# A change to a kernel

A Trainium2 kernel in raw Bass. Each change is traced through the code before it is run; then its result is given, and at the end why.

## The inputs

From the reference program:

~~~python
D_MODEL = 2048
BATCH = 1
SEQ = 256
DEPTH = 1
DEC_BATCH = 8
DEC_SEQ = 4
PAST_LEN = 2048
PAGE_SIZE = 128
D_MIX = D_MODEL
D_MLSTM = D_MIX // 2
N_HEADS = 4
HEAD_DIM = D_MLSTM // N_HEADS
D_CONV = D_MIX - D_MLSTM
CONV_WIDTH = 31
D_FF = 5632
CHUNK = 64
EPS = 1e-6
FFN_RES = 0.5
D_IN = 4 * D_MLSTM + 2 * D_CONV + 2 * N_HEADS
kernel_name = "hymba_mlstm_conformerconv_macaron_step"
_drawn_inputs = setup_inputs
def setup_inputs(seed: int = 0) -> dict:
    key = jax.random.key(seed)
    ks = iter(jax.random.split(key, 40))
    nrm = lambda shape, s: jax.random.normal(next(ks), shape, jnp.float32) * s
    gain = lambda shape: 1.0 + nrm(shape, 0.05)
    Lr = DEPTH
    b_f = jnp.broadcast_to(jnp.linspace(3.0, 6.0, N_HEADS, dtype=jnp.float32), (Lr, N_HEADS)) + nrm((Lr, N_HEADS), 0.01)
    return {
        "x_prompt": nrm((BATCH, SEQ, D_MODEL), 1.0),
        "x_sample": nrm((DEC_BATCH, DEC_SEQ, D_MODEL), 1.0),
        "state_mlstm_C": nrm((Lr, DEC_BATCH, N_HEADS, HEAD_DIM, HEAD_DIM), 0.1),
        "state_mlstm_n": nrm((Lr, DEC_BATCH, N_HEADS, HEAD_DIM), 0.1),
        "state_mlstm_m": nrm((Lr, DEC_BATCH, N_HEADS), 1.0),
        "state_conv": nrm((Lr, DEC_BATCH, CONV_WIDTH - 1, D_CONV), 0.5),
        "g_ffn1_pre": gain((Lr, D_MODEL)),
        "w_ffn1_gate": nrm((Lr, D_MODEL, D_FF), D_MODEL ** -0.5),
        "w_ffn1_up": nrm((Lr, D_MODEL, D_FF), D_MODEL ** -0.5),
        "w_ffn1_down": nrm((Lr, D_FF, D_MODEL), D_FF ** -0.5),
        "g_ffn1_post": gain((Lr, D_MODEL)),
        "g_mix_pre": gain((Lr, D_MODEL)),
        "w_in": nrm((Lr, D_MODEL, D_IN), D_MODEL ** -0.5),
        "b_igate": nrm((Lr, N_HEADS), 0.1),
        "b_fgate": b_f,
        "w_dw": nrm((Lr, CONV_WIDTH, D_CONV), CONV_WIDTH ** -0.5),
        "b_dw": nrm((Lr, D_CONV), 0.02),
        "g_conv_ln": gain((Lr, D_CONV)),
        "b_conv_ln": nrm((Lr, D_CONV), 0.02),
        "w_out": nrm((Lr, D_MIX, D_MODEL), D_MIX ** -0.5),
        "g_mix_post": gain((Lr, D_MODEL)),
        "g_ffn2_pre": gain((Lr, D_MODEL)),
        "w_ffn2_gate": nrm((Lr, D_MODEL, D_FF), D_MODEL ** -0.5),
        "w_ffn2_up": nrm((Lr, D_MODEL, D_FF), D_MODEL ** -0.5),
        "w_ffn2_down": nrm((Lr, D_FF, D_MODEL), D_FF ** -0.5),
        "g_ffn2_post": gain((Lr, D_MODEL)),
    }
def setup_inputs(seed=0):
    import zlib
    import numpy as np
    out = dict(_drawn_inputs(seed))
    spreads = {}
    factors = {'b_dw': 3.473, 'b_conv_ln': 7.614, 'g_ffn2_post': 3.455}
    for name, (base, spread) in spreads.items():
        noise = np.random.default_rng([zlib.crc32(name.encode()), seed]).standard_normal(out[name].shape)
        drawn = base * np.exp(spread * noise) if base else spread * noise
        out[name] = __import__('jax').numpy.asarray(drawn.astype(out[name].dtype))
    for name, factor in factors.items():
        out[name] = (out[name] * factor).astype(out[name].dtype)
    return out
~~~

## The kernel

This version passes the check below. Parts that the changes do not touch are left out, as marked.

~~~python
from contextlib import ExitStack
import concourse.bass as bass
import concourse.mybir as mybir
import numpy as np
F32 = mybir.dt.float32
F32R = mybir.dt.float32r
ALU = mybir.AluOpType
ACT = mybir.ActivationFunctionType
AX_X = mybir.AxisListType.X
P = 128
D_MODEL = 2048
D_FF = 5632
SEQ = 256
NB, NT = 8, 4
NS = NB * NT
TOK = SEQ + NS
H, DH = 4, 256
DC = DH // P
# ... lines 19 to 23 left out
XC = D_MODEL // P
CC = D_CONV // P
CH = 8
# ... lines 27 to 39 left out
LAST_BANK = 5
# ... lines 41 to 46 left out
EARLY_P, EARLY_T = FFN_PIECES, FFN_TILES
HEAD_P, HEAD_T = EARLY_P + XC // CH, EARLY_T + 1
OUT_P, OUT_T = EARLY_P + H * HEAD_TILES * XC // CH, EARLY_T + H * HEAD_TILES
# ... lines 50 to 57 left out
R_BM, R_EM, R_WI, R_GK, ROWS = 0, TOK, 2 * TOK, 2 * TOK + NS, 3 * TOK + NS
PADT = 1 + SEQ + NB * (1 + NT)
# ... lines 60 to 68 left out
GATE_M = 32
TAP_PAIRS = (4, 3, 3, 4)
TAPS_FROM = (13, 10, 10, 10)
LATE = (2, 0, 0, 3)
QUERY_AT = ((16, 4), (14, 1), (14, 1), (16, 1))
ATTEND_AT = ((17, 5), (15, 5), (15, 5), (17, 5))
# ... lines 75 to 80 stand in the diff
        for n, kind in enumerate(("a0", "b0", "a1", "b1")):
            if (h, kind) != EARLY:
# ... lines 83 to 105 left out
class Chain:
    def __init__(self, eng, sem):
        self.eng, self.sem, self.base, self.k, self.i, self.per = eng, sem, 0, 0, None, 0
    def link(self, ins):
        ins.then_inc(self.sem, 1)
        self.k += 1
        self.eng.wait_ge(self.sem, at(self.base + self.k, self.per, self.i))
    def enter(self, i, per):
        self.base, self.k, self.i, self.per = self.base + self.k, 0, i, per
    def leave(self, times):
        assert self.k == self.per, (self.k, self.per)
        self.base, self.k, self.i, self.per = self.base + self.per * times, 0, None, 0
def hybrid_layer_kernel(nc, stream, x_in, vecs, gate_w, gate_vec, c_in, n_in, conv_in,
                        y_out, cp_out, np_out, cs_out, ns_out, m_out, conv_out):
    with ExitStack() as ctx:
        def sb(name, shape, dt=F32):
            return ctx.enter_context(nc.sbuf_tensor(name, shape, dt))
        def sem(name):
            return ctx.enter_context(nc.semaphore(name))
# ... lines 125 to 131 left out
        ident = sb("ident", [P, P])
# ... lines 133 to 142 left out
        arena = [-(-nc.sbuf_base // 32) * 32]
        pad_bytes = -(-4 * PADT // 32) * 32
        def place(name, shape, dt=F32, where=None):
            t = nc.alloc_sbuf_tensor_at(name, shape, dt, offset=where if where is not None else arena[0])
            if where is None:
                arena[0] += -(-4 * int(np.prod(shape[1:])) // 32) * 32
            return t
        xl_at = arena[0]
        xl = place("xl", [P, XC, TOK], F32R)
        row_copy = nc.dram_tensor("row_copy", [H, ROWS], F32, kind="Internal").ap()
# ... lines 153 to 160 left out
        arena[0] = mix_at
        mh = place("mh", [P, D_MLSTM // P, TOK], F32R)
        ml = place("ml", [P, D_MLSTM // P, TOK], F32R)
        qkvo = place("qkvo", [P, 4, DC, TOK])
        yc = place("yc", [P, CC, TOK])
        c_at = arena[0]
        C = place("C", [P, NB, DC, DH])
        lfb = place("lfb", [H, PADT], F32, c_at)
        lfm = place("lfm", [H, PADT], F32, c_at + pad_bytes)
        igp = place("igp", [H, PADT], F32, c_at + 2 * pad_bytes)
# ... lines 171 to 173 left out
        bc = place("bc", [P, 2, ROWS])
        vtok = place("vtok", [P, 2, DH])
        k4 = place("k4", [P, DH], F32R)
        v4 = place("v4", [P, DH], F32R)
        vs = place("vs", [P, DH])
        wt = place("wt", [P, SEQ + P + NS])
        st = place("st", [P, SEQ + P + NS])
        col = place("col", [P, 6, H])
        qw = place("qw", [P, DC, 2, NS])
        assert arena[0] <= y_end, (arena, y_end)
        arena[0] = y_end
        gt = place("gt", [H, 5, TOK], F32, arena[0])
        vm_at = arena[0]
# ... lines 187 to 193 stand in the diff
        upad = place("upad", [P, 2, UP_W])
        prod_at = arena[0]
# ... lines 196 to 202 stand in the diff
        n0 = place("n0", [P, H, DC, NB])
        nns = place("nns", [P, H, DC, NB])
# ... lines 205 to 211 stand in the diff
        sel = place("sel", [P, NS + H])
        gv = place("gv", [H, 2 + NB])
        mout = place("mout", [H, 1 + NB])
# ... lines 215 to 221 stand in the diff
        bank = [psum[:, i, :] for i in range(8)]
# ... lines 223 to 246 left out
        dve_chain, pool_chain = sem("dve_chain"), sem("pool_chain")
        pads_ready, gf_ready, az_ready, e_ready, ln_ready = (sem("pads_ready"), sem("gf_ready"), sem("az_ready"),
                                                             sem("e_ready"), sem("ln_ready"))
        args_ready, rows_ready, m_ready = sem("args_ready"), sem("rows_ready"), sem("m_ready")
        rows_stored, bc_landed = sem("rows_stored"), [sem(f"bc_landed{n}") for n in range(2)]
# ... lines 252 to 256 left out
        tr_done, dec_hi, dec_lo, vm_ready, tr_evicted = (sem("tr_done"), sem("dec_hi"), sem("dec_lo"),
                                                         sem("vm_ready"), sem("tr_evicted"))
        kv4_ready = sem("kv4_ready")
        qw_ready, den_ready = sem("qw_ready"), sem("den_ready")
        qc_done, qc_evicted, cu_done, cu_evicted = (sem("qc_done"), sem("qc_evicted"), sem("cu_done"),
                                                    sem("cu_evicted"))
# ... lines 263 to 274 left out
        old_first, y_second, x_first, x_second = (sem("old_first"), sem("y_second"), sem("x_first"),
# ... lines 276 to 281 stand in the diff
        turned, late_turned = sem("turned"), sem("late_turned")
# ... lines 283 to 286 left out
        def padded(row, k):
            if k == 0:
                return row[:, 1:1 + SEQ]
            return row[:, 1 + SEQ:PADT].rearrange("h (b t) -> h b t", b=NB)[:, :, 1:1 + NT]
        def resets(row):
            return row[:, 1 + SEQ:PADT].rearrange("h (b t) -> h b t", b=NB)[:, :, 0:1]
        def compact(row, k):
# ... lines 294 to 301 stand in the diff
        def conv_b(h, j):
# ... lines 303 to 362 left out
        def _(pe):
# ... lines 364 to 530 left out
            def to_token_major(h):
# ... lines 532 to 535 left out
                for j, src in enumerate((2, 1)):
                    for c in range(DC):
                        mm = pe.transpose(bank[7][:, (2 * j + c) * P:(2 * j + c + 1) * P],
# ... lines 539 to 542 left out
                for t in range(2):
                    for c in range(DC):
                        mm = pe.transpose(bank[5][:, (2 * t + c) * P:(2 * t + c + 1) * P],
                                          qkvo[:, 2, c, t * P:(t + 1) * P], ident[:, :])
                mm.then_inc(tr_done, 1)
            def scores(h):
                pe.wait_ge(tile_evicted, tile_of(h, "q1") + 1)
                pe.wait_ge(dec_lo, h + 1)
# ... lines 551 to 555 left out
                for c in range(DC):
                    mm = pe.matmul(bank[7][:, SEQ + P:SEQ + P + NS], kv4[:, 0, c, :], q[:, c, SEQ:TOK],
                                   start=(c == 0), stop=(c == DC - 1))
                mm.then_inc(sc_done, 1)
            def query_memory(h):
# ... lines 561 to 564 left out
                    pe.wait_ge(ln_t, CC)
                for r in range(NB // Q_GROUP):
# ... lines 567 to 573 stand in the diff
            def denominators(h):
                pe.wait_ge(st_ready, h + 1)
                pe.wait_ge(sums_ready, h + 1)
                out = bank[7]
                pe.matmul(out[:, 0:P], ones[:, :], st[:, 0:P], start=True, stop=False, skip_group_check=True)
                pe.matmul(out[:, P:TOK], ones[:, :], scr[:, 4, P:TOK], start=False, stop=True, skip_group_check=True)\
                    .then_inc(num_done, 1)
            def attend(h):
                pe.wait_ge(tr_evicted, h + 1)
                pe.wait_ge(sums_ready, h + 1)
                pe.wait_ge(qc_evicted, h + 1)
                for e in range(DC):
                    out = bank[5 + e]
                    cols = slice(e * P, (e + 1) * P)
                    pe.matmul(out[:, 0:SEQ], vtok[:, 0, cols], st[:, 0:SEQ], start=True, stop=False,
                              skip_group_check=True)
                    pe.matmul(out[:, P:SEQ], vtok[:, 1, cols], st[:, SEQ:SEQ + P], start=False, stop=True,
# ... lines 591 to 607 stand in the diff
                else:
                    pe.wait_ge(late_turned, h)
                for t in range(2):
                    for c in range(DC):
                        mm = pe.transpose(bank[6][:, (2 * t + c) * P:(2 * t + c + 1) * P],
                                          late_kv[:, h, 2 + c, t * P:(t + 1) * P], ident[:, :])
                mm.then_inc(turned, 1)
            def prompt_memory(h):
# ... lines 616 to 621 left out
                for c in range(DC):
                    for t in range(2):
                        mm = pe.matmul(out[:, c * DH:(c + 1) * DH], late_kv[:, h, 2 + t, c * P:(c + 1) * P],
                                       late_kv[:, h, t, :], start=(t == 0), stop=(t == 1))
                mm.then_inc(late_done, 1)
            def ln_mean():
                pe.wait_ge(ysum_added, 2 * H)
                pe.matmul(bank[4][:, 0:TOK], ones[:, :], ysum[:, :], start=True, stop=True).then_inc(ln_sum, 1)
# ... lines 630 to 636 stand in the diff
                    if (h, k, j) == (0, 6, 2):
                        token_columns()
# ... lines 639 to 644 left out
                    if (k, j) == ((14, 5) if h else (15, 1)):
# ... lines 646 to 654 stand in the diff
                    gate_sums()
# ... lines 656 to 660 left out
            for p in range(MIX_FROM, MIX):
# ... lines 662 to 667 left out
                for j in range(CH):
                    k = p % 2 * CH + j
                    last = multiply(T, g, j, k, xh, xl, k == 0, k == XC - 1)
                    if j == CH - 1:
                        last.then_inc(piece_done, 1)
# ... lines 673 to 681 left out
            for n in range(4 * early):
# ... lines 683 to 689 left out
                last = multiply(OUT_T + q, OUT_P + p, j, k, mh, ml, k == 0, False)
# ... lines 691 to 738 left out
        def _(act):
# ... lines 740 to 854 left out
            def down_body(g, T, tiles, n, per, i, half, sq_from, d0, norm_at):
                t = 0
                for p in range(per):
                    split_hi(g + p + LOOK, per, i)
                    if (p + 1) * CH >= (t + 1) * n:
                        if half == 1:
# ... lines 861 to 865 left out
                            if c < XC - 1:
                                act.wait_ge(tile_evicted, T + t + 1)
                                src = y[:, c, :]
                            else:
                                act.wait_ge(piece_done, g + per)
                                src = bank[LAST_BANK][:, 0:TOK]
                            act.wait_ge(ssq_added, SQ_BUFS + sq_from + c - 1)
                            if c < XC - 1:
                                act.activation(sq[:, c % 2, :], src, ACT.Square).then_inc(sq_ready, 1)
# ... lines 875 to 879 left out
                            elif c == XC - 1:
                                act.activation(y[:, c, :], src, ACT.Copy).then_inc(tile_evicted, 1)
# ... lines 882 to 889 left out
            def gate_logs():
# ... lines 891 to 893 left out
                act.activation(g_e, g_az, ACT.Exp, scale=-1.0).then_inc(e_ready, 1)
                act.wait_ge(e_ready, 1)
                act.activation(bank[4][0:H, 0:TOK], g_e, ACT.Ln, bias=ones[0:H, 0:1]).then_inc(ln_ready, 1)
            def gate_rows():
                act.wait_ge(args_ready, 1)
                for k in range(2):
# ... lines 900 to 911 stand in the diff
                    act.activation(scr[:, 2:4, :], scr[:, 5:7, :], ACT.Sigmoid).then_inc(sigb_ready, 2)
# ... lines 913 to 924 left out
            def spread_rows(h):
                act.dma_start(bc[:, h % 2, :], row_copy[h:h + 1, :].broadcast_to([P, ROWS])).then_inc(bc_landed[h % 2], 16)
            def head_part(h, k):
                if k == 6 and h:
                    act.wait_ge(cs_stored, 16 * h)
                    act.dma_start(C[:, :, :, :], c_in[h]).then_inc(c_landed, 16)
                if h >= 2 and k == 0:
                    act.wait_ge(cu_evicted, NB * (h - 1))
# ... lines 933 to 939 stand in the diff
                    if h == 0:
# ... lines 941 to 945 left out
                    act.activation(wt[:, 0:SEQ], bc[:, h % 2, R_BM:R_BM + SEQ], ACT.Exp, bias=col[:, 0, h:h + 1])
                    act.activation(wt[:, SEQ:SEQ + P], bc[:, h % 2, R_BM + P:R_BM + SEQ], ACT.Exp, bias=col[:, 2, h:h + 1])
                    act.wait_ge(cap_added, h + 1)
                    act.activation(wt[:, SEQ + P:SEQ + P + NS], wt[:, SEQ + P:SEQ + P + NS], ACT.Exp,
                                   bias=col[:, 4, h:h + 1]).then_inc(w_exp, 1)
# ... lines 951 to 958 stand in the diff
                    if h:
                        act.wait_ge(cu_done, NB * h)
                    act.wait_ge(turn_ready, 2)
# ... lines 962 to 969 stand in the diff
                        act.wait_ge(late_stored, 32 * h)
                    act.activation(vtok[:, :, :].rearrange("p t e -> p (t e)"), bank[5][:, :], ACT.Copy)\
                       .then_inc(tr_evicted, 1)
                if k == 12:
                    act.wait_ge(tr_evicted, h + 1)
# ... lines 975 to 985 stand in the diff
                    act.dma_start(cs_out[h], C[:, :, :, :]).then_inc(cs_stored, 16)
            def gate_part(h, o):
                if o in (2, 4):
# ... lines 989 to 994 left out
                    act.activation(qkvo[:, 3, e, :], scr[:, 3, :], ACT.Sigmoid).then_inc(osig_ready, 1)
                if o in ((7, 7) if h == H - 1 else (5, 7)):
                    for e in (0, 1) if h == H - 1 else ((o - 5) // 2,):
                        act.wait_ge(hm_ready, 2 * h + e + 1)
                        act.activation(mh[:, h * DC + e, :], bank[5 + e][:, 0:TOK], ACT.Copy).then_inc(hm_hi, 1)
# ... lines 1000 to 1095 left out
        def _(dve):
# ... lines 1097 to 1244 left out
            def down_body(g, T, tiles, n, per, i, half, d0):
                t = 0
                for p in range(per):
                    split_lo(g + p + LOOK, per, i)
                    if (p + 1) * CH >= (t + 1) * n:
# ... lines 1250 to 1259 left out
                        else:
                            ins = dve.tensor_tensor(out, src, out, ALU.add)
                        ins.then_inc(tile_evicted, 1)
            def evict(p):
# ... lines 1264 to 1266 left out
                src = bank[tile_bank(T)][:, 0:TOK]
                dve.wait_ge(piece_done, HEAD_P + p)
                if kind[0] == "a":
                    if h:
                        dve.wait_ge(u_ready, 2 if (h, j) == (1, 1) else 2 * h + j)
                    ins = dve.tensor_tensor(conv_a(h, j), src, rstd[:, :], ALU.mult)
                elif kind[0] == "b":
                    if h:
                        dve.wait_ge(sigb_ready, 2 * h + j)
                    ins = dve.tensor_tensor(conv_b(h, j), src, rstd[:, :], ALU.mult)
                elif kind[0] == "k":
                    ins = dve.scalar_tensor_tensor(out=qkvo[:, 1, j, :], in0=src, scalar=DH ** -0.5, in1=rstd[:, :],
                                                   op0=ALU.mult, op1=ALU.mult)
                elif kind[0] == "v":
                    ins = dve.tensor_tensor(qkvo[:, 2, j, :], src, rstd[:, :], ALU.mult)
                elif kind[0] == "q":
                    ins = dve.tensor_tensor(qkvo[:, 0, j, :], src, rstd[:, :], ALU.mult)
                else:
                    if 2 * h + j:
                        dve.wait_ge(osig_ready, 2 * h + j)
                    ins = dve.tensor_tensor(scr[:, 3, :], src, rstd[:, :], ALU.mult)
# ... lines 1288 to 1297 left out
            dve.wait_ge(pads_ready, 2)
            dve.tensor_copy(resets(igp), m0)
            dve.wait_ge(consts_ready, 1)
            dve.wait_ge(sel_zero, 1)
            for n in range(2):
# ... lines 1303 to 1309 stand in the diff
            dve.wait_ge(piece_done, HEAD_P + MIX_FROM)
            gates, raw_f, raw_i = bank[7], bank[4][0:H, 0:TOK], bank[7][0:H, 0:TOK]
            log_f, b_run = bank[4][0:H, 0:TOK], bank[tile_bank(EARLY_T)][0:H, 0:PADT]
            bm_dec = bank[4][0:H, 0:NS].rearrange("h (b t) -> h b t", b=NB)
            dve.wait_ge(gates_done, 1)
            link(dve.tensor_tensor(raw_f, gates[NS:NS + H, 0:TOK], rstd[NS:NS + H, :], ALU.mult))
            dve.tensor_scalar(g_f, raw_f, gv[:, 1:2], None, ALU.add).then_inc(gf_ready, 1)
            link(dve.tensor_tensor(raw_i, raw_i, rstd[0:H, :], ALU.mult))
            for k in range(2):
                last = dve.tensor_scalar(padded(igp, k), compact(raw_i, k), gv[:, 0:1], None, ALU.add)
            last.then_inc(gates_read, 1)
# ... lines 1321 to 1325 left out
            for row in (lfm, lfb):
                for k in range(2):
                    last = dve.scalar_tensor_tensor(out=padded(row, k), in0=compact(g_f, k), scalar=0.0,
                                                    in1=compact(log_f, k), op0=ALU.min, op1=ALU.subtract)
            link(last)
            dve.wait_ge(tile_evicted, EARLY_T + 1)
            dve.tensor_tensor_scan(b_run, one[:, :], lfb[:, :], 0.0, ALU.mult, ALU.add)
            link(dve.tensor_tensor_scan(mrun[:, :], lfm[:, :], igp[:, :], 0.0, ALU.add, ALU.max))
            for k in range(2):
# ... lines 1335 to 1346 stand in the diff
            dve.tensor_copy(mout[:, 0:1], mrun[:, SEQ:SEQ + 1])
# ... lines 1348 to 1357 stand in the diff
                acc = bank[4][:, j * SEQ:(j + 1) * SEQ]
# ... lines 1359 to 1362 left out
                else:
                    dve.wait_ge(tap_chain, n - 1)
                    ins = dve.scalar_tensor_tensor(out=out, in0=up_prompt(j, SEQ, k), scalar=w, in1=acc,
                                                   op0=ALU.mult, op1=ALU.add)
                ins.then_inc(tap_chain, 1)
            def conv_decode(h):
                for j in range(2):
# ... lines 1370 to 1377 left out
                    dve.tensor_reduce(y_dec, prod[:, :, :, :], AX_X, ALU.add).then_inc(red_ready, 1)
# ... lines 1379 to 1384 left out
            def conv_part(h, c):
                if c == TAPS_FROM[h]:
                    dve.wait_ge(u_ready, 2 * h + 2)
                    dve.wait_ge(args_ready, 1)
                    if h:
                        dve.wait_ge(cu_evicted, NB * h)
                first = TAP_PAIRS[h] * (c - TAPS_FROM[h])
                if 0 <= first < TAPS:
                    for k in range(first, min(first + TAP_PAIRS[h], TAPS)):
# ... lines 1394 to 1397 left out
            def head_part(h, k):
                late = LATE[h] > 0
                if k == 7 and h == 0:
                    dve.wait_ge(colT_done, 1)
# ... lines 1402 to 1431 stand in the diff
                    dve.wait_ge(sc_done, h + 1)
# ... lines 1433 to 1436 left out
                    n = SEQ + P
                    dve.tensor_tensor(st[:, 0:n], bank[7][:, 0:n], wt[:, 0:n], ALU.mult)
# ... lines 1439 to 1446 stand in the diff
                       .then_inc(sums_ready, 1)
                if k == (16 if late else 15):
                    dve.wait_ge(qc_done, h + 1)
                    dve.wait_ge(turn_ready, 2)
                    dve.scalar_tensor_tensor(out=qct[:, :], in0=bank[4][:, 0:DH], scalar=turn[:, 0:1], in1=vs[:, :],
                                             op0=ALU.mult, op1=ALU.add).then_inc(qc_evicted, 1)
# ... lines 1453 to 1456 left out
                if k == 15:
                    dve.wait_ge(num_done, 3 * h + 1)
                    den = bank[7][:, 0:TOK]
                    link(dve.scalar_tensor_tensor(out=scr[:, 4, :], in0=den, scalar=-1.0,
                                                  in1=bc[:, h % 2, R_EM:R_EM + TOK], op0=ALU.mult, op1=ALU.max))
                    dve.tensor_tensor(scr[:, 4, :], den, scr[:, 4, :], ALU.max).then_inc(den_ready, 1)
# ... lines 1463 to 1471 stand in the diff
                                             op1=ALU.add).then_inc(cu_evicted, 1)
                if k == 22 and late:
                    new_normaliser(h)
            def new_normaliser(h):
                dve.wait_ge(kg_ready, h + 1)
                dve.tensor_reduce(nnp[:, h, :], scr[:, 5:7, 0:SEQ], AX_X, ALU.add)
                g_st = bc[:, h % 2, R_WI:R_GK].rearrange("p (b t) -> p b t", b=NB)[:, :, NT - 1:NT]
                for c in range(DC):
                    dve.tensor_tensor(ntmp[:, c, :], n0[:, h, c, :], g_st.rearrange("p b t -> p (b t)"), ALU.mult)
                link(dve.tensor_reduce(nred[:, :, :].rearrange("p c b -> p (c b)"),
                                       scr[:, 5:7, SEQ:TOK].rearrange("p c (b t) -> p c b t", b=NB), AX_X, ALU.add))
                dve.tensor_tensor(nns[:, h, :, :], ntmp[:, :, :], nred[:, :, :], ALU.add).then_inc(nn_ready, 1)
            def gate_part(h, o):
                late = h == H - 1
                if o in ((6,) if late else (4, 6)):
                    for e in (0, 1) if late else (o // 2 - 2,):
# ... lines 1488 to 1490 left out
                        dve.tensor_tensor(head, head, qkvo[:, 3, e, :], ALU.mult).then_inc(hm_ready, 1)
                if o in ((7,) if late else (6, 8)):
                    for e in (0, 1) if late else (o // 2 - 3,):
                        dve.wait_ge(hm_hi, 2 * h + e + 1)
                        dve.tensor_tensor(ml[:, h * DC + e, :], bank[5 + e][:, 0:TOK],
                                          mh[:, h * DC + e, :].bitcast(F32), ALU.subtract).then_inc(mix_ready, 1)
# ... lines 1497 to 1575 left out
        def _(pool):
# ... lines 1577 to 1642 left out
            pool.wait_ge(pool_chain, 1)
            pool.affine_select(out=ident[:, :], in_=ident[:, :], compare_op=ALU.not_equal, fill=1.0, base=0,
                               pattern=[[-1, P]], channel_multiplier=1).then_inc(consts_ready, 1)
# ... lines 1646 to 1655 left out
            pool.dma_start(n0[:, :, :, :], n_in).then_inc(small_landed, 16)
            pool.memset(lfb[:, :], 0.0)
            pool.memset(lfm[:, :], -3.0e38)
            pool.memset(igp[:, :], 0.0)
            pool.memset(mask4[:, :, :], 1.0)
            pool.memset(one[:, :], 1.0).then_inc(pads_ready, 1)
            pool.wait_ge(pads_ready, 1)
            pool.memset(resets(one), 0.0)
            pool.memset(one[:, 0:1], 0.0)
# ... lines 1665 to 1689 stand in the diff
                for j in ((0, 1) if c == 11 else ()) if h == 0 else {7 if h == 1 else 5: (0,), 9: (1,)}.get(c, ()):
# ... lines 1691 to 1695 left out
                    a, sig = qkvo[:, 3, 0, :] if (h, f"a{j}") == EARLY else conv_a(h, j), conv_sig(h, j)
# ... lines 1697 to 1705 left out
            def head_part(h, k):
                if k == 8:
# ... lines 1708 to 1717 left out
                    for c in range(DC):
                        last = pool.tensor_tensor(scr[:, 5 + c, :], qkvo[:, 1, c, :], bc[:, h % 2, R_GK:R_GK + TOK], ALU.mult)
                    last.then_inc(kg_ready, 1)
                if k == 10:
                    pool.wait_ge(w_exp, h + 1)
                    diag = wt[:, 0:2 * SEQ - P].rearrange("p (k l) -> p k l", l=P)[:, 0:3:2, :]
                    pool.affine_select(out=diag, in_=diag, compare_op=ALU.is_ge, fill=0.0, base=0,
                                       pattern=[[0, 2], [1, P]], channel_multiplier=-1).then_inc(w_ready, 1)
# ... lines 1726 to 1809 left out
    col = lambda v: v.reshape(-1, P).T
# ... lines 1811 to 1843 left out
~~~

## The check

Each version is built for the chip and then run in the instruction-level simulator with its race detector on. The run must end, and the outputs must be finite and agree with the reference within bounds. A version can fail by a data race, a semaphore race, a deadlock, NaN or inf, wrong values, a read of memory that it has not written, or a refusal by the build. The simulator fills memory that was never written with NaN and refuses most reads of bytes that still belong to an earlier tile.

## Change 1, to the kernel above

~~~diff
--- before.py
+++ after.py
@@ -75,6 +75,9 @@
 MIX_FROM = (FIRST - 1) * XC // CH
 DVE_LO = {h + k for h in KEYS_AT[1:3] for k in (12, 13, 14, 20, 21)} | {h + k for h in KEYS_AT[:1] for k in (18, 20)} | {MIX + k for k in (-9, -6, -5, -4, -1, 0, 1, 2, 4)}
 Q_GROUP = 4
+PAR = NB // Q_GROUP
+COPIES = P // NS
+UPDATE_ORDER = (0, 2, 1, 3, 4, 6, 5, 7)
 def tile_kinds():
     kinds = [None] * (H * HEAD_TILES - 1)
     for h in range(H):
@@ -187,7 +190,8 @@
         gwt_at = vm_at + 4 * 5 * TOK
         gwt = place("gwt", [P, XC, GATE_M], F32, gwt_at)
         assert gwt_at + 4 * XC * GATE_M <= vm_at + 4 * NB * DH
-        vm = place("vm", [P, NB, DH], F32R)
+        vm = place("vm", [P, PAR, DH], F32R, vm_at)
+        arena[0] += 4 * NB * DH
         late_kv = place("late_kv", [P, H, 4, DH], F32, xl_at)
         late_c = place("late_c", [P, H, DC, DH], F32, vm_at)
         upad_at = arena[0]
@@ -196,7 +200,9 @@
         prod = place("prod", [P, NT, NB, TAPS])
         lnb = place("lnb", [P, 7, TOK], F32, upad_at)
         assert upad_at + 4 * 7 * TOK <= arena[0]
-        mask4 = place("mask4", [P, 4, NB], F32, prod_at)
+        mask4 = place("mask4", [P, Q_GROUP, PAR], F32, prod_at)
+        low8 = place("low8", [P, P // 8], F32, prod_at + 64)
+        low16 = place("low16", [P, P // 16], F32, prod_at + 128)
         rows = place("rows", [H, R_GK], F32, prod_at)
         both = place("both", [NS + H, SEQ + P], F32, prod_at + 4 * R_GK)
         assert prod_at + 4 * (R_GK + SEQ + P) <= arena[0]
@@ -205,7 +211,9 @@
         nnp = place("nnp", [P, H, DC])
         nred = place("nred", [P, DC, NB])
         ntmp = place("ntmp", [P, DC, NB])
-        mask = place("mask", [P, NB])
+        mask = place("mask", [P, PAR])
+        side = place("side", [P, 2, 2])
+        colv = place("colv", [P, 2, H])
         qwn = place("qwn", [P, DC, NS])
         cap = place("cap", [P, NS])
         turn = place("turn", [P, 2])
@@ -215,7 +223,7 @@
         assert arena[0] <= nc.sbuf_usable_end, (arena, nc.sbuf_usable_end)
         rowc, rowg = both[0:H, :], both[NS:NS + H, :]
         ysum = rpost
-        own = bass.AP(ident, 0, [[P, P], [Q_GROUP * NT, NB // Q_GROUP], [NS + NT, Q_GROUP], [1, NT]])
+        own = bass.AP(ident, 0, [[P, P], [NS + NT, Q_GROUP], [COPIES * NT, PAR], [1, NT]])
         qct = sq[:, :, :].rearrange("p a t -> p (a t)")[:, 0:DH]
         kv4 = cpr[:, :, :].rearrange("p c e -> p (c e)").rearrange("p (a c m) -> p a c m", a=2, c=DC)
         psum = ctx.enter_context(nc.psum_tensor("bank", [P, 8, 512], F32))
@@ -276,6 +284,7 @@
                                                   sem("x_second"))
         nn_ready = sem("nn_ready")
         cap_ready, cap_added = sem("cap_ready"), sem("cap_added")
+        low_ready, side_ready, colv_ready = sem("low_ready"), sem("side_ready"), sem("colv_ready")
         turn_ready, sums_ready = sem("turn_ready"), sem("sums_ready")
         late_stored, late_landed = sem("late_stored"), sem("late_landed")
         late_done, late_copied = sem("late_done"), sem("late_copied")
@@ -294,8 +303,10 @@
             if k == 0:
                 return row[:, 0:SEQ]
             return row[:, SEQ:TOK].rearrange("h (b t) -> h b t", b=NB)
-        def four(ap):
-            return ap.unsqueeze(2).broadcast_to([P, DC, P // NS, NS])
+        def copied(ap):
+            return ap.unsqueeze(2).broadcast_to([ap.shape[0], NB, COPIES, NT])
+        def in_copies(ap):
+            return ap.rearrange("p (b j t) -> p b j t", j=COPIES, t=NT)
         g_f, g_az, g_e, g_arg, g_wi = (gt[:, k, :] for k in range(5))
         def conv_a(h, j):
             return scr[:, j if h == 0 else 0, :]
@@ -567,7 +578,7 @@
                     for c in range(DC):
                         for j in range(Q_GROUP):
                             mm = pe.matmul(bank[4][NS * j:NS * (j + 1), 0:DH], qw[:, c, r, :],
-                                           C[:, r * Q_GROUP + j, c, :], start=(r + c == 0),
+                                           C[:, PAR * j + r, c, :], start=(r + c == 0),
                                            stop=(r == NB // Q_GROUP - 1 and c == DC - 1), skip_group_check=True,
                                            tile_position=(0, NS * j))
                 mm.then_inc(qc_done, 1)
@@ -591,17 +602,21 @@
                               skip_group_check=True)
                     pe.matmul(out[:, SEQ:TOK], qct[:, cols], st[:, SEQ + P:SEQ + P + NS], start=False, stop=True,
                               skip_group_check=True).then_inc(num_done, 1)
-            def update_memory(h, b):
-                if b < 2:
-                    pe.wait_ge(den_ready if b == 0 else qc_evicted, h + 1)
+            def update_memory(h, n):
+                if n:
+                    pe.wait_ge(cu_evicted, NB * h + 2 * n)
                 else:
-                    pe.wait_ge(cu_evicted, NB * h + b - 1)
-                pe.wait_ge(vm_ready, NB * h + b + 1)
-                out = bank[4 if b % 2 else 7]
+                    pe.wait_ge(den_ready, h + 1)
+                    pe.wait_ge(qc_evicted, h + 1)
+                    pe.wait_ge(vm_ready, PAR * (h + 1))
                 for c in range(DC):
-                    mm = pe.matmul(out[:, c * DH:(c + 1) * DH], k4[:, c * P:(c + 1) * P], vm[:, b, :],
-                                   start=True, stop=True)
-                mm.then_inc(cu_done, 1)
+                    for b in UPDATE_ORDER[2 * n:2 * n + 2]:
+                        g, r = divmod(b, PAR)
+                        own_rows = slice(NS * g, NS * (g + 1))
+                        mm = pe.matmul(bank[4 if g % 2 else 7][:, c * DH:(c + 1) * DH], k4[own_rows, c * P:(c + 1) * P],
+                                       vm[own_rows, r, :], start=True, stop=True, tile_position=(NS * g, 0))
+                        if c == DC - 1:
+                            mm.then_inc(cu_done, 1)
             def key_turns(h):
                 if h == 0:
                     pe.wait_ge(late_landed, 16)
@@ -630,7 +645,7 @@
             def ln_squares():
                 pe.wait_ge(ln_pair, 1)
                 pe.matmul(bank[4][:, 0:TOK], ones[:, :], lnb[:, 0, :], start=True, stop=True).then_inc(ln_sqsum, 1)
-            updates = {(16, 1): 0, (16, 4): 1, (16, 7): 2, (17, 2): 3, (17, 5): 4, (18, 0): 5, (18, 3): 6, (18, 6): 7}
+            updates = {(16, 1): 0, (16, 7): 1, (17, 5): 2, (18, 3): 3}
             def between(p, j):
                 for h in range(H):
                     k = p - KEYS_AT[h]
@@ -646,9 +661,9 @@
                         denominators(h)
                     if (k, j) == ATTEND_AT[h]:
                         attend(h)
-                    b = updates.get((k - LATE[h], j))
-                    if b is not None:
-                        update_memory(h, b)
+                    n = updates.get((k - LATE[h], j))
+                    if n is not None:
+                        update_memory(h, n)
                 if (p, j) == (MIX_FROM, 3):
                     pe.wait_ge(xsq_sum, 2)
                     feature_sums()
@@ -900,12 +915,14 @@
                     act.activation(compact(rows[:, R_EM:R_EM + TOK], k), padded(mrun, k), ACT.Exp, scale=-1.0)\
                        .then_inc(rows_ready, 1)
                 act.activation(rowg[:, 0:SEQ], rowc[:, 0:SEQ], ACT.Exp, bias=rows[:, SEQ - 1:SEQ]).then_inc(rows_ready, 1)
-                act.activation(rowg[:, SEQ:SEQ + P].rearrange("h (j i) -> h j i", i=NS),
-                               g_arg[:, 0:NS].unsqueeze(1).broadcast_to([H, P // NS, NS]), ACT.Exp).then_inc(rows_ready, 1)
+                act.activation(in_copies(rowg[:, SEQ:SEQ + P]),
+                               copied(g_arg[:, 0:NS].rearrange("h (b t) -> h b t", t=NT)), ACT.Exp).then_inc(rows_ready, 1)
                 act.activation(rows[:, R_WI:R_GK], g_wi[:, 0:NS], ACT.Exp).then_inc(rows_ready, 1)
                 act.wait_ge(rows_ready, 5)
                 act.dma_start(row_copy[:, 0:R_GK], rows[:, :]).then_inc(rows_stored, 16)
-                act.dma_start(row_copy[:, R_GK:ROWS], rowg[:, 0:TOK]).then_inc(rows_stored, 16)
+                act.dma_start(row_copy[:, R_GK:R_GK + SEQ], rowg[:, 0:SEQ]).then_inc(rows_stored, 16)
+                act.dma_start(row_copy[:, R_GK + SEQ:ROWS].rearrange("h (b t) -> h b t", t=NT),
+                              in_copies(rowg[:, SEQ:SEQ + P])[:, :, 0, :]).then_inc(rows_stored, 16)
             def conv_part(h, c):
                 if h == 0 and c == 9:
                     act.wait_ge(tile_evicted, tile_of(0, "b1") + 1)
@@ -933,7 +950,7 @@
                     act.wait_ge(nn_ready, h - 1)
                     spread_rows(h)
                 if h == 0 and k == 6:
-                    act.wait_ge(rows_stored, 32)
+                    act.wait_ge(rows_stored, 48)
                     spread_rows(0)
                     spread_rows(1)
                 if k == 9:
@@ -951,8 +968,9 @@
                 if k == 8:
                     act.wait_ge(tile_evicted, tile_of(h, "v1") + 1)
                     for n in range(2):
-                        last = act.activation(kv4[:, n, :, :].rearrange("p c (j t) -> p c j t", j=P // NS),
-                                              four(qkvo[:, 1 + n, :, SEQ:TOK]), ACT.Copy)
+                        for c in range(DC):
+                            last = act.activation(in_copies(kv4[:, n, c, :]), copied(
+                                qkvo[:, 1 + n, c, SEQ:TOK].rearrange("p (b t) -> p b t", t=NT)), ACT.Copy)
                     last.then_inc(kv4_ready, 1)
                 if k == 10:
                     act.wait_ge(tr_done, 2 * h + 1)
@@ -962,8 +980,9 @@
                     if h:
                         act.wait_ge(qc_evicted, h)
                     act.activation(vs[:, :], bank[7][:, 0:DH], ACT.Copy, scale=turn[:, 1:2])
-                    act.activation(v4[:, :], bank[7][:, 0:DH], ACT.Copy, scale=col[:, 5, h:h + 1])
-                    act.activation(k4[:, :], bank[7][:, DH:2 * DH], ACT.Copy).then_inc(dec_hi, 1)
+                    act.wait_ge(colv_ready, 1)
+                    act.activation(v4[:, :], bank[7][:, 0:DH], ACT.Copy, scale=colv[:, 1, h:h + 1])
+                    act.activation(k4[:, :], bank[7][:, DH:2 * DH], ACT.Copy, scale=side[:, 1, 0:1]).then_inc(dec_hi, 1)
                 if k == 11:
                     act.wait_ge(tr_done, 2 * h + 2)
                     if h:
@@ -975,11 +994,11 @@
                     act.dma_start(late[h][:, 0:2, :], vtok[:, :, :]).then_inc(late_stored, 16)
                     act.wait_ge(kg_ready, h + 1)
                     act.dma_start(late[h][:, 2:4, :], scr[:, 5:7, 0:SEQ]).then_inc(late_stored, 16)
-                if k in (12, 13):
+                if k == 12:
                     act.wait_ge(dec_lo, h + 1)
                     act.wait_ge(mask_ready, 1)
-                    for b in range(4 * (k - 12), 4 * (k - 11)):
-                        act.activation(vm[:, b, :], v4[:, :].bitcast(F32), ACT.Copy, scale=mask[:, b:b + 1])\
+                    for r in range(PAR):
+                        act.activation(vm[:, r, :], v4[:, :].bitcast(F32), ACT.Copy, scale=mask[:, r:r + 1])\
                            .then_inc(vm_ready, 1)
                 if k == 20 + LATE[h]:
                     act.wait_ge(cu_evicted, NB * (h + 1))
@@ -1303,7 +1322,7 @@
                 dve.tensor_reduce(sel[:, NS * n:NS * n + H],
                                   ident[:, :].rearrange("p (j m) -> p m j", m=GATE_M)[:, H * n:H * (n + 1), :], AX_X,
                                   ALU.add).then_inc(sel_ready, 1)
-            dve.tensor_reduce(mask[:, :], mask4[:, :, :].rearrange("p j b -> p b j"), AX_X, ALU.add)\
+            dve.tensor_reduce(mask[:, :], mask4[:, :, :].rearrange("p g r -> p r g"), AX_X, ALU.add)\
                .then_inc(mask_ready, 1)
             pre_factor(2)
             dve.wait_ge(rstd_ready, 2)
@@ -1335,12 +1354,10 @@
                 dve.tensor_tensor(compact(rows[:, R_BM:R_BM + TOK], k), padded(b_run, k), padded(mrun, k), ALU.subtract)
             dve.wait_ge(both_zero, 1)
             dve.tensor_tensor(rowc[:, 0:SEQ], padded(igp, 0), padded(b_run, 0), ALU.subtract)
-            four_dec = [H, P // NS, NB, NT]
-            dve.tensor_tensor(rowc[:, SEQ:SEQ + P].rearrange("h (j b t) -> h j b t", j=P // NS, t=NT),
-                              padded(igp, 1).unsqueeze(1).broadcast_to(four_dec),
-                              padded(b_run, 1).unsqueeze(1).broadcast_to(four_dec), ALU.subtract)
+            dve.tensor_tensor(in_copies(rowc[:, SEQ:SEQ + P]), copied(padded(igp, 1)), copied(padded(b_run, 1)),
+                              ALU.subtract)
             link(dve.tensor_tensor(bm_dec, padded(b_run, 1), padded(mrun, 1), ALU.subtract))
-            dve.tensor_tensor(g_arg[:, 0:NS].rearrange("h (b t) -> h b t", b=NB), compact(rowc, 1),
+            dve.tensor_tensor(g_arg[:, 0:NS].rearrange("h (b t) -> h b t", b=NB), in_copies(rowc[:, SEQ:SEQ + P])[:, :, 0, :],
                               bm_dec[:, :, NT - 1:NT].broadcast_to([H, NB, NT]), ALU.add)
             dve.tensor_tensor(g_wi[:, 0:NS].rearrange("h (b t) -> h b t", b=NB), bm_dec,
                               m0.broadcast_to([H, NB, NT]), ALU.add).then_inc(args_ready, 1)
@@ -1348,10 +1365,14 @@
             dve.tensor_copy(mout[:, 1:1 + NB].rearrange("h (b t) -> h b t", t=1),
                             padded(mrun, 1)[:, :, NT - 1:NT]).then_inc(m_ready, 1)
             dve.wait_ge(cap_ready, 1)
-            dve.tensor_reduce(ntmp[:, 0, :].rearrange("p (r j) -> p r j", j=Q_GROUP), own, AX_X, ALU.add)
+            dve.tensor_reduce(ntmp[:, 0, :].rearrange("p (g r) -> p g r", r=PAR), own, AX_X, ALU.add)
             link(dve.tensor_reduce(turn[:, 1:2], cap[:, :], AX_X, ALU.max))
             dve.tensor_reduce(turn[:, 0:1], ntmp[:, 0, :], AX_X, ALU.add).then_inc(turn_ready, 1)
             dve.tensor_scalar(turn[:, 1:2], turn[:, 1:2], 0.0, None, ALU.is_ge).then_inc(turn_ready, 1)
+            dve.wait_ge(low_ready, 2)
+            dve.tensor_reduce(side[:, 0, 0:1], low16[:, :], AX_X, ALU.add)
+            link(dve.tensor_reduce(side[:, 0, 1:2], low8[:, :], AX_X, ALU.add))
+            dve.tensor_scalar(side[:, 1, :], side[:, 0, :], -2.0, 1.0, ALU.mult, ALU.add).then_inc(side_ready, 1)
             def tap(h, j, k):
                 n = 2 * TAPS * h + 2 * k + j
                 w = vec[:, V_TAP + (2 * h + j) * TAPS + k:V_TAP + (2 * h + j) * TAPS + k + 1]
@@ -1402,30 +1423,36 @@
                     dve.tensor_copy(col[:, :, :].rearrange("p k h -> p (k h)"), bank[7][:, 0:6 * H])\
                        .then_inc(col_ready, 1)
                     dve.wait_ge(col_ready, 1)
+                    dve.wait_ge(side_ready, 1)
+                    for n in range(2):
+                        last = dve.tensor_scalar(colv[:, n, :], col[:, 5, :], side[:, n, 1:2], None, ALU.mult)
+                    last.then_inc(colv_ready, 1)
+                    dve.wait_ge(colv_ready, 1)
                 if k == 11:
                     dve.wait_ge(dec_hi, h + 1)
-                    for r in (NS, 3 * NS):
-                        dve.scalar_tensor_tensor(out=v4[r:r + NS, :], in0=bank[7][r:r + NS, 0:DH],
-                                                 scalar=col[r:r + NS, 5, h:h + 1], in1=v4[r:r + NS, :].bitcast(F32),
-                                                 op0=ALU.mult, op1=ALU.subtract)
-                    half = slice(2 * NS, P)
-                    dve.tensor_tensor(k4[half, :], bank[7][half, DH:2 * DH], k4[half, :].bitcast(F32), ALU.subtract)\
-                       .then_inc(dec_lo, 1)
+                    dve.scalar_tensor_tensor(out=v4[:, :], in0=bank[7][:, 0:DH], scalar=colv[:, 0, h:h + 1],
+                                             in1=v4[:, :].bitcast(F32), op0=ALU.mult, op1=ALU.add)
+                    dve.scalar_tensor_tensor(out=k4[:, :], in0=bank[7][:, DH:2 * DH], scalar=side[:, 0, 0:1],
+                                             in1=k4[:, :].bitcast(F32), op0=ALU.mult, op1=ALU.add).then_inc(dec_lo, 1)
                 if k == 12:
                     dve.wait_ge(tile_evicted, tile_of(h, "q1") + 1)
                     dve.wait_ge(bc_landed[h % 2], 16 * (h // 2 + 1))
                     if h:
                         dve.wait_ge(num_done, 3 * h)
-                    n, groups = Q_GROUP * NT, NB // Q_GROUP
-                    w = bc[:, h % 2, R_WI:R_GK].rearrange("p (r i) -> p r i", r=groups).unsqueeze(1)
-                    link(dve.tensor_tensor(bass.AP(qw, 0, [[DC * groups * NS, P], [groups * NS, DC], [NS + n, groups], [1, n]]),
-                                           qkvo[:, 0, :, SEQ:TOK].rearrange("p c (r i) -> p c r i", r=groups),
-                                           w.broadcast_to([P, DC, groups, n]), ALU.mult))
-                    for r in range(groups):
-                        old = n0[:, h, :, Q_GROUP * r:Q_GROUP * (r + 1)].unsqueeze(3).broadcast_to([P, DC, Q_GROUP, NT])
-                        last = dve.tensor_tensor(qwn[:, :, n * r:n * (r + 1)].rearrange("p c (b t) -> p c b t", t=NT),
-                                                 qw[:, :, r, n * r:n * (r + 1)].rearrange("p c (b t) -> p c b t", t=NT),
-                                                 old, ALU.mult)
+                    n = Q_GROUP * NT
+                    for r in range(PAR):
+                        w = bc[:, h % 2, R_WI:R_GK].rearrange("p (g r t) -> p r g t", r=PAR, t=NT)[:, r, :, :].unsqueeze(1)
+                        last = dve.tensor_tensor(
+                            qw[:, :, r, n * r:n * (r + 1)].rearrange("p c (g t) -> p c g t", t=NT),
+                            qkvo[:, 0, :, SEQ:TOK].rearrange("p c (g r t) -> p c r g t", r=PAR, t=NT)[:, :, r, :, :],
+                            w.broadcast_to([P, DC, Q_GROUP, NT]), ALU.mult)
+                    link(last)
+                    for r in range(PAR):
+                        old = n0[:, h, :, :].rearrange("p c (g r) -> p c r g", r=PAR)[:, :, r, :].unsqueeze(3)\
+                            .broadcast_to([P, DC, Q_GROUP, NT])
+                        last = dve.tensor_tensor(
+                            qwn[:, :, :].rearrange("p c (g r t) -> p c r g t", r=PAR, t=NT)[:, :, r, :, :],
+                            qw[:, :, r, n * r:n * (r + 1)].rearrange("p c (g t) -> p c g t", t=NT), old, ALU.mult)
                     link(last)
                     dve.tensor_tensor(qwn[:, 0, :], qwn[:, 0, :], qwn[:, 1, :], ALU.add).then_inc(qw_ready, 1)
                 if k == 13:
@@ -1439,8 +1466,8 @@
                     dve.wait_ge(tr_evicted, h + 1)
                     again = bank[5][:, 0:P + NS]
                     link(dve.tensor_tensor(again, bank[7][:, SEQ:n + NS], wt[:, SEQ:n + NS], ALU.mult))
-                    dve.tensor_tensor(st[:, n:n + NS].rearrange("p (r j t) -> p r j t", j=Q_GROUP, t=NT),
-                                      again[:, P:P + NS].rearrange("p (r j t) -> p r j t", j=Q_GROUP, t=NT),
+                    dve.tensor_tensor(st[:, n:n + NS].rearrange("p (g r t) -> p g r t", r=PAR, t=NT),
+                                      again[:, P:P + NS].rearrange("p (g r t) -> p g r t", r=PAR, t=NT),
                                       own, ALU.add).then_inc(st_ready, 1)
                     dve.tensor_tensor(scr[:, 4, P:SEQ], again[:, 0:P], st[:, P:SEQ], ALU.add)
                     dve.tensor_tensor(scr[:, 4, SEQ:TOK], again[:, P:P + NS], qwn[:, 0, :], ALU.add)\
@@ -1463,9 +1490,10 @@
                     dve.wait_ge(den_ready, h + 1)
                     dve.reciprocal(scr[:, 4, :], scr[:, 4, :]).then_inc(rden_ready, 1)
                 first = k - 16 - LATE[h]
-                for b in ((0, 1, 2), (3, 4), (5, 6, 7))[first] if 0 <= first < 3 else ():
-                    dve.wait_ge(cu_done, NB * h + b + 1)
-                    src = bank[4 if b % 2 else 7][:, :]
+                for n in ((0, 1), (2, 3), (4, 5, 6, 7))[first] if 0 <= first < 3 else ():
+                    dve.wait_ge(cu_done, NB * h + n + 1)
+                    b = UPDATE_ORDER[n]
+                    src = bank[4 if b // PAR % 2 else 7][:, :]
                     Cb = C[:, b, :, :].rearrange("p c e -> p (c e)")
                     g_st = bc[:, h % 2, R_WI + b * NT + NT - 1:R_WI + (b + 1) * NT]
                     dve.scalar_tensor_tensor(out=Cb, in0=Cb, scalar=g_st, in1=src, op0=ALU.mult,
@@ -1665,25 +1693,36 @@
             for j in range(2):
                 pool.memset(up_prompt(j, HIST), 0.0)
             pool.affine_select(out=mask4[:, :, :], in_=mask4[:, :, :], compare_op=ALU.is_ge, fill=0.0, base=0,
-                               pattern=[[-NS, 4], [-NT, NB]], channel_multiplier=1).then_inc(pool_chain, 1)
+                               pattern=[[-NS, Q_GROUP], [-COPIES * NT, PAR]], channel_multiplier=1).then_inc(pool_chain, 1)
             pool.wait_ge(pool_chain, 2)
-            pool.affine_select(out=mask4[:, :, :], in_=mask4[:, :, :], compare_op=ALU.is_ge, fill=0.0, base=NT - 1,
-                               pattern=[[NS, 4], [NT, NB]], channel_multiplier=-1).then_inc(pads_ready, 1)
+            pool.affine_select(out=mask4[:, :, :], in_=mask4[:, :, :], compare_op=ALU.is_ge, fill=0.0,
+                               base=COPIES * NT - 1, pattern=[[NS, Q_GROUP], [COPIES * NT, PAR]], channel_multiplier=-1)\
+                .then_inc(pads_ready, 1)
             pool.memset(both[:, :], 0.0).then_inc(both_zero, 1)
             pool.memset(ysum[:, :], 0.0)
-            turns = cap[:, :].rearrange("p (r j t) -> p r j t", j=Q_GROUP, t=NT)
+            turns = cap[:, :].rearrange("p (g r t) -> p r g t", r=PAR, t=NT)
             pool.memset(cap[:, :], 0.0).then_inc(pool_chain, 1)
             pool.wait_ge(pool_chain, 3)
             for n, (cm, step) in enumerate(((1, 0), (-1, 1))):
-                for r in range(NB // Q_GROUP):
-                    for lo, hi, at0 in ((0, 3, NS), (3, 4, 12 - (NS + NT) * 3)):
+                for r in range(PAR):
+                    for lo, hi, at0 in ((0, 3, NT), (3, 4, NS * 3 - (NS + NT) * 3)):
                         last = pool.affine_select(out=turns[:, r, lo:hi, :], in_=turns[:, r, lo:hi, :],
                                                   compare_op=ALU.is_ge, fill=-3.0e38,
-                                                  base=-cm * (at0 + Q_GROUP * NT * r + (NS + NT) * lo),
+                                                  base=-cm * (at0 + COPIES * NT * r + (NS + NT) * lo),
                                                   pattern=[[-cm * (NS + NT), hi - lo], [step, NT]], channel_multiplier=cm)
                 last.then_inc(cap_ready if n else pool_chain, 1)
                 if n == 0:
                     pool.wait_ge(pool_chain, 4)
+            for low, n in ((low8, 4), (low16, 8)):
+                pool.memset(low[:, :], 1.0).then_inc(pool_chain, 1)
+            pool.wait_ge(pool_chain, 6)
+            for low, n in ((low8, 4), (low16, 8)):
+                pool.affine_select(out=low[:, :], in_=low[:, :], compare_op=ALU.is_ge, fill=0.0, base=-n,
+                                   pattern=[[-2 * n, P // (2 * n)]], channel_multiplier=1).then_inc(pool_chain, 1)
+            pool.wait_ge(pool_chain, 8)
+            for low, n in ((low8, 4), (low16, 8)):
+                pool.affine_select(out=low[:, :], in_=low[:, :], compare_op=ALU.is_ge, fill=0.0, base=2 * n - 1,
+                                   pattern=[[2 * n, P // (2 * n)]], channel_multiplier=-1).then_inc(low_ready, 1)
             pool.wait_ge(xsq_sum, 2)
             split_lo(EARLY_P + 12)
             def conv_part(h, c):
~~~

### Trace

**Step 1. Hunks in order.**
- Constants: PAR=2, COPIES=4, UPDATE_ORDER.
- `vm` shrinks to [P,2,DH] at `vm_at`, and the arena still advances by 4·NB·DH.
- `mask4` becomes [P,4,2] at `prod_at`. New `low8` [P,16] sits at `prod_at + 64`, and `low16` [P,8] at `prod_at + 128`.
- `mask`, `side`, `colv`, the `own` pattern and the semaphores low_ready, side_ready and colv_ready.
- Helpers `copied` and `in_copies`.
- PE: the C index in `query_memory`; `update_memory` in row-tiled pairs on banks 7 and 4; a new `updates` table.
- ACT: copy order in rowg; three stores on rows_stored with wait 48; kv4, v4, k4 and vm.
- DVE: mask, rowc, g_arg, turn, side, colv, v4/k4 lows, qw/qwn, st, C evictions.
- Pool: mask4, cap and low8/low16 selects.

**Step 2. Partition layout.** `in_copies` gives p = 16b + 4j + t. With b = 2g + r this is p = 32g + 16r + 4j + t. mask4 is one for 32g+16r ≤ p ≤ 32g+16r+15, so `mask[p, r]` picks batch parity r. A K=32 matmul on quadrant g with `vm[own_rows, r, :]` therefore sums exactly the four copies of batch 2g+r.

**Step 3. Does query memory match `own`?** qw columns 16r+4g+t hold batch 2g+r. Quadrant j multiplies them by `C[:, PAR*j+r]`, so the useful row is 32g+16r+4g+t = 36g+16r+t. `own` has steps 36, 16, 1, which agrees. The cap rows start at 36g+16r+4 for g=0..2 (copy g+1). For g=3 they start at -12+108+16r = 96+16r (copy 0), while `own` there is 108+16r. The two sets never meet, and the upper bound start+t gives the causal limit.

**Step 4. PSUM in the row-tiled updates.** The PSUM page warns that different row tiles may not write one bank at the same time. Pair n=0 is b=0,2: g=0 on bank 7 and g=1 on bank 4. n=1 is b=1,3: banks 7, 4. n=2 is b=4,6: g=2 on bank 7, g=3 on bank 4. n=3 is b=5,7, likewise. Each new pair waits `cu_evicted, NB*h + 2*n`, after both earlier evictions. Within a pair the banks differ, and both c halves of a bank use one row tile. At n=0, `den_ready` and `qc_evicted` free banks 7 and 4. No collision follows.

**Step 5. Can the update waits deadlock?** PE n=0 gives cu_done 2; DVE slot 16 evicts n=0,1. PE (16,7) waits 2 and gives 4. DVE slot 17 evicts to 4. PE (17,5) waits 4 and gives 6. DVE slot 18 evicts n=4,5, PE (18,3) waits 6 and gives 8, then DVE evicts 6,7. The last eviction now needs an earlier PE slot than before. vm reuse is covered by ACT's `wait_ge(cu_done, NB * h)` at k=10, before its k=12 writes. The loop closes.

**Step 6. Row stores.** GK now goes in two pieces, 256 and 32 columns. The third takes copy 0 as [H,8,4] on both sides. Three stores give 48, and `spread_rows(0)` waits 48. Whether an unseen line waits on rows_stored before reusing `prod` is not shown.

**Step 7. K/V hi-lo algebra, taking side as intended.** low16 marks j≥2 and low8 marks odd j. ACT writes k4 = round(k·(1−2s)), and DVE adds s·k: round(k) for s=0, k−round(k) for s=1. v4 does the same through colv. The four copies give all hi/lo products. This rests wholly on side being 0 or 1 in each partition.

**Step 8. Who owns the bytes of low8 and low16 until they are read?** `rows = place("rows", [H, R_GK], F32, prod_at)` covers bytes 0..2431 from prod_at on partitions 0..3. low8 covers bytes 64..127 and low16 bytes 128..159 on all partitions. On partitions 0..3, low8 is therefore `rows[:, 16:32]` and low16 is `rows[:, 32:40]`. R_BM is 0, so these are bm columns.

DVE order: `dve.tensor_tensor(compact(rows[:, R_BM:R_BM + TOK], k), padded(b_run, k), padded(mrun, k), ALU.subtract)` comes first. At k=0 it writes rows[:, 0:256]. Only later, after mout and turn, comes `dve.wait_ge(low_ready, 2)` and the reduces of low16 and low8. mask4 avoided this, being reduced before the rows write; the low tiles are reduced after it.

**Step 9. Both possible orders of Pool.** If Pool fills the tiles before DVE writes rows, the reduces read bm values on partitions 0..3. If Pool fills them after, bm columns 16..39 of every head are replaced by 0 or 1 before or while ACT stores rows. Neither order is correct.

**Step 10. Is the pair ordered, or a race?** Pool's low selects precede `pool.wait_ge(xsq_sum, 2)` and `split_lo(EARLY_P + 12)` on Pool. DVE writes rows only after `dve.wait_ge(piece_done, HEAD_P + MIX_FROM)`. Those PE pieces appear to need Pool's low split, which would order Pool's writes first through PE. The body of split_lo and the value of FIRST are left out, so an unordered pair is not excluded. `both_zero` is incremented before the low memsets and orders nothing here. The later DVE reduces follow the rows write through links, so that pair is no race.

**Step 11. Size of the damage in the ordered case.** On partition p=0..3, side[:,0,1] is the sum of sixteen b−m values of head p, and side[:,0,0] the sum of eight. m is a running maximum near the largest input gate, so these sums are finite and typically tens below zero, not 0. The combined k4 row becomes (1−s)k and the v4 row (1−s')v. These are copy 0, t=0..3 of batch 0, so the new C of batch 0 is wrong by a large factor in every head, and goes out to cs_out.

**Step 12. Remaining places.** kv4 with per-c `copied` views has three free dims. The qw/qwn views are [P,2,4,4], in bounds. colv is waited on by ACT and DVE. pool_chain reaches 6 after two memsets and 8 after two selects. Nothing else is found.

**Step 13. Weighing.** The overlay of low8/low16 on rows spoils the result on every schedule. Wrong finite values in the batch 0 memory are the leading forecast, with a reported race between Pool's low writes and DVE's rows write as the alternative if the piece chain does not order them.

Verdict before the run: it gives wrong values (chance of passing: 5 in 100).

### Result

The version failed with a data race.

~~~text
RaceCondition: Single-core race (core 0)
WRITE(rows_84) without proper synchronization with prior op WRITE(low8_82) which is Pool instruction #230, but this WRITE is only synchronized with Pool instructions through #214.
Prior Instruction I-13392 :  PL TensorScalarAffineSelect wait:S[pool_chain]>=8 out=[dt.float32@low8_82_set:[[16, 128], [1, 16]]] in=[R[Pool_zero], dt.float32@low8_82_set:[[16, 128], [1, 16]]] base=7 pattern=[[8, 16]] channel_multiplier=-1 compare_op=AluOpType.is_ge fill_value=nan  update:S[low_ready]++1
Current Instruction I-11429 : DVE TensorTensor wait:S[dve_chain]>=10 out=[dt.float32@rows_84_set:[[608, 4], [1, 256]]] in=[dt.float32@bank_set+2561:[[4096, 4], [1, 256]], dt.float32@mrun_62_set+1:[[297, 4], [1, 256]]] op=AluOpType.subtract 
~~~

## Trying a fix

Steps 8 to 10 found it. Pool #230 is the `low8` select with `base=7`; DVE's first `rows` write is ordered only through Pool #214. The repair can put the `low_ready` wait and both reduces before that write, as `mask4` has, without needing extra space.

~~~diff
--- before.py
+++ after.py
@@ -1325,4 +1325,8 @@
             dve.tensor_reduce(mask[:, :], mask4[:, :, :].rearrange("p g r -> p r g"), AX_X, ALU.add)\
                .then_inc(mask_ready, 1)
+            dve.wait_ge(low_ready, 2)
+            dve.tensor_reduce(side[:, 0, 0:1], low16[:, :], AX_X, ALU.add)
+            link(dve.tensor_reduce(side[:, 0, 1:2], low8[:, :], AX_X, ALU.add))
+            dve.tensor_scalar(side[:, 1, :], side[:, 0, :], -2.0, 1.0, ALU.mult, ALU.add).then_inc(side_ready, 1)
             pre_factor(2)
             dve.wait_ge(rstd_ready, 2)
@@ -1370,8 +1374,4 @@
             dve.tensor_reduce(turn[:, 0:1], ntmp[:, 0, :], AX_X, ALU.add).then_inc(turn_ready, 1)
             dve.tensor_scalar(turn[:, 1:2], turn[:, 1:2], 0.0, None, ALU.is_ge).then_inc(turn_ready, 1)
-            dve.wait_ge(low_ready, 2)
-            dve.tensor_reduce(side[:, 0, 0:1], low16[:, :], AX_X, ALU.add)
-            link(dve.tensor_reduce(side[:, 0, 1:2], low8[:, :], AX_X, ALU.add))
-            dve.tensor_scalar(side[:, 1, :], side[:, 0, :], -2.0, 1.0, ALU.mult, ALU.add).then_inc(side_ready, 1)
             def tap(h, j, k):
                 n = 2 * TAPS * h + 2 * k + j
~~~

DVE now waits for both final Pool selects and reads the low tiles before it writes `rows`, so the race and the spoiled sums both go. Pool reaches those selects after `pads_ready` with waits on `pool_chain` only, so no cycle arises. The `link` count moves with its call and stays balanced. What remains is a fault hidden behind the race, such as a left-out wait on `pool_chain` or `rows_stored` that still uses an old count. Chance of passing: 80 in 100.

The patched version passed the check.

The pass confirms that the reported race is gone and that no second fault hid behind it in this check; the patched version was not run on a chip. The patch cures the fault and keeps every part of the change. It gives up an overlap: DVE now waits for Pool's `cap` and low selects before `pre_factor(2)`, though the wait is needed only before the first `rows` write.

## Why change 1 failed

The rule that decides the case is that two writes to the same bytes from different engines need synchronization, as the message says. mask4 also lies at `prod_at`. It was protected because DVE waits `pads_ready` at 2 and reduces mask4 before it writes `rows`.

The Trainium skill's architecture page says that the engines run in parallel and synchronize only through semaphores, so a chip could be harmed too: corrupted `side` or corrupted decay columns, depending on timing (not run).

The trace in hindsight. Step 8 found the right bytes and writers, and step 10 the right pair, but the verdict went to wrong values. Step 10 assumed without proof that PE pieces "appear to need Pool's low split", so that the Pool writes would be ordered. The message refutes that order: DVE's `rows` write is synchronized with Pool only through #214. The printed code has no DVE wait on a Pool increment that follows the low selects before the `rows` write. With no ordering shown, the race should have ranked first.

Step 11's damage holds only if the fills come before the `rows` write.

To carry over. When a scratch tile is overlaid on another engine's buffer, find the wait that orders the last write and last read of whichever tenant is used first before the other tenant's first write. If only an inferred chain through a third engine could do it, rank the race first.
